# A change to a kernel

A Trainium2 kernel in raw Bass. Each change is traced through the code before it is run; then its result is given, and at the end why.

## The inputs

From the reference program:

~~~python
D_MODEL = 1024
BATCH = 1
SEQ = 256
DEPTH = 1
HEAD_DIM = 64
N_HEADS = D_MODEL // HEAD_DIM
MOBA_HEADS = N_HEADS // 2
DIL_HEADS = N_HEADS - MOBA_HEADS
MOBA_WIDTH = MOBA_HEADS * HEAD_DIM
DIL_WIDTH = DIL_HEADS * HEAD_DIM
MIX_WIDTH = MOBA_WIDTH + DIL_WIDTH
IN_WIDTH = 3 * MIX_WIDTH
MOBA_BLOCK = 256
MOBA_TOPK = 3
MOBA_Q_CHUNK = 32
DIL_PAIRS = ((128, 1), (512, 4), (2048, 16))
DIL_BLOCK = 128
REL_BUCKETS = 32
REL_MAX_EXACT = 16
REL_MAX_DIST = 2048
PEER_HEADS = 8
PEER_N_KEYS = 128
PEER_N_EXPERTS = PEER_N_KEYS * PEER_N_KEYS
PEER_TOPK = 16
PEER_DK = 128
PEER_CHUNK = 128
DEEPNORM_ALPHA = (2 * DEPTH) ** 0.25
DEEPNORM_BETA = (8 * DEPTH) ** -0.25
LN_EPS = 1e-5
NEG_INF = -1e30
kernel_name = "hybrid_moba_dilated_peer_block"
_drawn_inputs = setup_inputs
def setup_inputs(seed: int = 0) -> dict:
    key = jax.random.key(seed)
    ks = jax.random.split(key, 17)
    f32 = jnp.float32
    def nrm(k, shape, s):
        return jax.random.normal(k, shape, f32) * s
    beta = DEEPNORM_BETA
    col_scale = jnp.concatenate([
        jnp.ones((2 * MOBA_WIDTH,), f32), jnp.full((MOBA_WIDTH,), beta, f32),
        jnp.ones((2 * DIL_WIDTH,), f32), jnp.full((DIL_WIDTH,), beta, f32)])
    return {
        "x": nrm(ks[0], (BATCH, SEQ, D_MODEL), 1.0),
        "c": nrm(ks[1], (BATCH, D_MODEL), 1.0),
        "w_ada": nrm(ks[2], (DEPTH, D_MODEL, 6 * D_MODEL), 0.2 * D_MODEL ** -0.5),
        "b_ada": nrm(ks[3], (DEPTH, 6 * D_MODEL), 0.01),
        "w_in": nrm(ks[4], (DEPTH, D_MODEL, IN_WIDTH), D_MODEL ** -0.5) * col_scale,
        "rel_bias": nrm(ks[5], (N_HEADS, REL_BUCKETS), 0.2),
        "gn_moba": 1.0 + nrm(ks[6], (DEPTH, MOBA_WIDTH), 0.02),
        "gn_dil": 1.0 + nrm(ks[7], (DEPTH, DIL_WIDTH), 0.02),
        "w_out": nrm(ks[8], (DEPTH, MIX_WIDTH, D_MODEL), beta * MIX_WIDTH ** -0.5),
        "ln1_g": 1.0 + nrm(ks[9], (DEPTH, D_MODEL), 0.02),
        "ln1_b": nrm(ks[10], (DEPTH, D_MODEL), 0.02),
        "w_q_peer": nrm(ks[11], (DEPTH, D_MODEL, PEER_HEADS * PEER_DK), D_MODEL ** -0.5),
        "sub_keys": nrm(ks[12], (DEPTH, 2, PEER_N_KEYS, PEER_DK // 2), (PEER_DK // 2) ** -0.5),
        "peer_u": nrm(ks[13], (DEPTH, PEER_N_EXPERTS, D_MODEL), beta * D_MODEL ** -0.5),
        "peer_v": nrm(ks[14], (DEPTH, PEER_N_EXPERTS, D_MODEL), beta),
        "ln2_g": 1.0 + nrm(ks[15], (DEPTH, D_MODEL), 0.02),
        "ln2_b": nrm(ks[16], (DEPTH, D_MODEL), 0.02),
    }
def setup_inputs(seed=0):
    import zlib
    import numpy as np
    out = dict(_drawn_inputs(seed))
    spreads = {}
    factors = {'gn_moba': 11.416, 'gn_dil': 12.071, 'ln2_g': 8.351, 'ln2_b': 8.225}
    for name, (base, spread) in spreads.items():
        noise = np.random.default_rng([zlib.crc32(name.encode()), seed]).standard_normal(out[name].shape)
        drawn = base * np.exp(spread * noise) if base else spread * noise
        out[name] = __import__('jax').numpy.asarray(drawn.astype(out[name].dtype))
    for name, factor in factors.items():
        out[name] = (out[name] * factor).astype(out[name].dtype)
    return out
~~~

## The kernel

This version passes the check below. Parts that the changes do not touch are left out, as marked.

~~~python
import math
from contextlib import ExitStack
import numpy as np
import concourse.bass as bass
from concourse import mybir
F32 = mybir.dt.float32
I32 = mybir.dt.int32
U32 = mybir.dt.uint32
ALU = mybir.AluOpType
ACT = mybir.ActivationFunctionType
AX = mybir.AxisListType
P = 128
D = 1024
T = 256
NT = T // P
KC = D // P
HD = 64
NH = 16
CH = 512
BUCKETS = 32
ROW = 384
# ... lines 22 to 27 left out
TOPK = 16
SLOTS = PH * TOPK
PAIR = 2 * TOPK
TURNS = SLOTS // PAIR
RING = 8
WRING = 4
TAKEN = -3e38
# ... lines 35 to 84 stand in the diff
    out = [("dot", i)]
    if i < len(HEAD1):
        out += [("piece", 1, j) for j in HEAD1[i]]
    head, j = divmod(i - TOPK // 2, TOPK)
    if head >= 0 and head + 2 < NT * PH and j < PIECES:
        out += [("piece", head + 2, j)]
    out += BESIDE.get(i, [])
    if i >= SLOTS:
        out += {SLOTS + 3: [("ln2a", 0)], SLOTS + 7: [("ln2b", 0)], SLOTS + 10: [("ln2c", 0, n) for n in range(2)]}.get(i, [])
    if i == FOLD:
        out += [("fold",)]
    return out + ([("slot", i - LAG)] if i >= LAG else [])
PLAN += [step for i in range(NT * SLOTS) for step in gather_steps(i)]
PLAN += [("slot", NT * SLOTS - LAG + i) for i in range(LAG)]
# ... lines 99 to 107 stand in the diff
RING_ROUND = [RING_AT[:i].count(r) for i, r in enumerate(RING_AT)]
RING_BEFORE = [max((j for j in range(i) if RING_AT[j] == r), default=None) for i, r in enumerate(RING_AT)]
PE_SLOTS = [i for i in range(NT * SLOTS) if i not in BY_DVE]
def unit_heads(u):
    t, g, par, half = UNITS[u]
    b0, n = (0, 4) if t == 0 else (2 * half, 2)
    return b0, n, 8 * g + 4 * par + b0
class Steps:
    def __init__(self, eng, sem):
        self.eng, self.sem, self.n = eng, sem, 0
    def then(self, ins):
        ins.then_inc(self.sem, 1)
        self.n = self.n + 1
    def settle(self):
        self.eng.wait_ge(self.sem, self.n)
def build(nc, A, out):
    ctx = ExitStack()
    with ctx:
        def sb(name, shape, dt=F32):
            return ctx.enter_context(nc.sbuf_tensor(name, shape, dt))
        def sem(name):
            return ctx.enter_context(nc.semaphore(name))
# ... lines 130 to 132 left out
        xT = xT_y[:].rearrange("p (k t) -> p k t", k=KC)
        y = xT_y[:].rearrange("p (t c) -> p t c", t=NT)
        hT_yT = sb("hT_yT", [P, KC * T])
        hT = hT_yT[:].rearrange("p (k t) -> p k t", k=KC)
        x = sb("x", [P, NT, D])
        QT_h2T = sb("QT_h2T", [P, KC * T])
        QT = QT_h2T[:].rearrange("p (b t) -> p b t", b=KC)
# ... lines 140 to 143 left out
        V_x1 = sb("V_x1", [P, NT, D])
# ... lines 145 to 147 left out
        toep = T_h2[:].rearrange("p (h k) -> p h k", h=NH)
        h2_0 = sb("h2_0", [P, D])
        yT = [part.rearrange("p (k c) -> p k c", k=KC) for part in (h2_0[:], hT_yT[:, 0:D])]
        h2 = (h2_0[:], T_h2[:, 0:D])
        mod = sb("mod", [P, 4, D])
        lnw = sb("lnw", [P, 4, D])
        diag = sb("diag", [P, DIAGS, P])
        places = [wring[:, n] for n in range(WRING)] + [tile[:].rearrange("p r (k n) -> p (r k) n", n=CH) for tile in (lnw,)]
        places += [H_s[:].rearrange("p (k n) -> p k n", n=CH)]
        ln1 = H_s[:, NT * D:].rearrange("p (r c) -> p r c", r=2)
        patches = [H_s[:, 0:2 * D].rearrange("p (k n) -> p k n", n=CH), xT_y[:, D:2 * D].rearrange("p (k n) -> p k n", n=CH), V_x1[:, 1:2, 0:CH],
                   diag[:].rearrange("p (r i) c -> p r (i c)", r=1)]
        patch_of = [(i, k) for i, patch in enumerate(patches) for k in range(patch.shape[1])]
# ... lines 161 to 167 stand in the diff
        probT = probs[:, 2 * CH:].rearrange("p (u k) -> p u k", u=2)
        halves["low"] = (probs[:], xT_y[:])
        onehot = probT[0:BUCKETS, 0, 0:ROW]
        maskrow = probT[0:NH, 1, 0:ROW]
        biasrow = prob[0:NH, 0, 0:ROW]
        relT = sb("relT", [BUCKETS, NH])
        consts = sb("consts", [P, P + TOPK])
        ident, iota = consts[:, 0:P], consts[:, P:P + TOPK]
        ones = sb("ones", [P, P])
        cin = sb("cin", [P, KC])
        ctanh = sb("ctanh", [P, KC])
        cact = sb("cact", [P, KC])
        badac = sb("badac", [P, 2 * KC])
        modc = sb("modc", [P, 2 * KC])
# ... lines 182 to 204 left out
        e_all = sb("e_all", [P, NT * SLOTS], I32)
        g_all = sb("g_all", [P, NT * SLOTS])
        pre = sb("pre", [P, PAIR])
        gel = sb("gel", [P, PAIR])
        weight = sb("weight", [P, PAIR])
        bank = [ctx.enter_context(nc.psum_tensor(f"bank{i}", [P, CH], F32))[:] for i in range(8)]
# ... lines 211 to 224 stand in the diff
        sq_ready = sem("sq_ready")
        mean_ready, std_ready = sem("mean_ready"), sem("std_ready")
        inverse_ready, h2_ready, rows2_ready = sem("inverse_ready"), sem("h2_ready"), sem("rows2_ready")
        set_ready = sem("set_ready")
        dve_step, act_step = sem("dve_step"), sem("act_step")
        best_ready, bexp_ready, e_ready, g_ready = sem("best_ready"), sem("bexp_ready"), sem("e_ready"), sem("g_ready")
        slot_in = [sem(f"slot_in{i}") for i in range(RING)]
        slot_done, half_done, dve_slot_done, weight_ready = sem("slot_done"), sem("half_done"), sem("dve_slot_done"), sem("weight_ready")
        dots_ready, diag_ready = sem("dots_ready"), sem("diag_ready")
        f_taken, out_ready, out_done = sem("f_taken"), sem("out_ready"), sem("out_done")
        def tile_sum(t):
            return (bank[STEP_BANKS:], bank[:2])[t]
        def spent(eng, i):
            if i in BY_DVE:
                eng.wait_ge(dve_slot_done, BY_DVE.index(i) + 1)
            else:
                eng.wait_ge(slot_done, PE_SLOTS.index(i) + 1)
        def filled(eng, step):
            b, n = PLACE[step]
            eng.wait_ge(bank_full[b], n + 1)
            return bank[b]
        def freed(step):
            return bank_free[PLACE[step][0]]
        def settle_bank(eng, step):
# ... lines 249 to 255 stand in the diff
            arrived(eng, n, 1)
            return places[W_PLACES[n]]
        def query_weights(eng, t, i):
            if t == 0 and i < 2:
                return lambda k, w=chunk(eng, ("q", 0)): w[:, k, :]
            part = "low" if i < 2 else "high"
            eng.wait_ge(wq_in[part], 32)
            w = [half.rearrange("p (k n) -> p k n", n=CH) for half in halves[part]]
            return lambda k: w[k // (KC // 2)][:, k % (KC // 2), :]
# ... lines 265 to 271 stand in the diff
            sp.dma_start(cin[:], A["c"]).then_inc(c_in, 16)
            def load(key, halves=(0, 1)):
                n = CHUNK[key]
                src = A["w"][n].rearrange("p (k n) -> p k n", k=KC)
# ... lines 276 to 299 stand in the diff
            load(("in", 4))
            filled(sp, ("qk", 1, 1))
            load(("ada", 6))
            summed(sp, 4)
# ... lines 304 to 314 stand in the diff
            load(("ada", 10))
            filled(sp, ("qk", 3, 1))
# ... lines 317 to 329 stand in the diff
            sp.wait_ge(rows2_ready, 1)
            load_half("high", 1)
            settle_bank(sp, ("S", 7))
            load_half("high", 0)
            filled(sp, ("PV", len(UNITS) - 1))
            load_half("low", 0)
            for g in range(2):
                filled(sp, ("wo", 1, g, 1))
            sp.dma_start(lnw[0:1].rearrange("p r c -> p (r c)"), A["ln"]).then_inc(lnw_in, 16)
            filled(sp, ("yT", 1, 0))
            filled(sp, ("yT", 1, 1))
            sp.wait_ge(sq_ready, 2)
            filled(sp, ("q", 0, 3))
            load_half("low", 1)
            for t in range(NT):
                for n in range(2):
                    half = slice(CH * n, CH * n + CH)
                    sp.wait_ge(out_ready, 2 * t + n + 1)
                    sp.dma_start(out[0, P * t:P * t + P, half], V_x1[:, t, half]).then_inc(out_done, 16)
            sp.wait_ge(out_done, 16 * 2 * NT)
        @block.tensor
        def _(pe):
            def open_bank(step):
                b, n = PLACE[step]
                if n:
                    pe.wait_ge(bank_free[b], n)
                return bank[b], bank_full[b]
            def product(dst, lhs, rhs, n=KC):
                for k in range(n):
                    last = nc.tensor.matmul(dst, lhs(k), rhs(k), start=(k == 0), stop=(k == n - 1))
                return last
            def slot(i):
                t, s = divmod(i, SLOTS)
                m = PE_SLOTS.index(i)
                pe.wait_ge(diag_ready, m + 1)
                for n in range(2):
                    last = nc.tensor.matmul(tile_sum(t)[n], diag[:, m % DIAGS, :],
                                            ring[:, RING_AT[i], D + CH * n:D + CH * n + CH],
                                            start=(s == 0), stop=(s == SLOTS - 1))
# ... lines 369 to 389 stand in the diff
            for step in PLAN:
                kind = step[0]
                if kind == "fold":
                    pe.wait_ge(dve_slot_done, len(BY_DVE))
                    for n in range(2):
                        nc.tensor.matmul(tile_sum(0)[n], ident, dve_sum[:, CH * n:CH * n + CH], start=False, stop=False)
# ... lines 396 to 442 stand in the diff
                    product(dst[:], lambda k: hT[:, k, P * t:P * t + P], lambda k: w[:, k, :]).then_inc(full, 1)
                elif kind == "lnb":
                    r, n = step[1:]
                    pe.wait_ge(lnw_in, 16)
                    nc.tensor.matmul(dst[:], ones[0:1, :], lnw[0:1, r, CH * n:CH * n + CH], start=True, stop=True).then_inc(full, 1)
                elif kind == "modrow":
                    pe.wait_ge(set_ready, 1)
                    pe.wait_ge(acc_ready, step[1] + 5)
                    nc.tensor.matmul(dst[:], ones[:], acc[:, step[1] % 4, :], start=True, stop=True).then_inc(full, 1)
                elif kind == "S":
                    t, g, par, half = UNITS[step[1]]
                    b0, n, _ = unit_heads(step[1])
# ... lines 455 to 459 left out
                    for j in range(n):
                        last = nc.tensor.matmul(dst[:, keys * j:keys * j + keys], QT[r, 4 * g + b0 + j, P * t:P * t + P],
                                                KT[r, 4 * g + b0 + j, 0:keys], start=True, stop=True)
                    last.then_inc(full, 1)
                elif kind == "Tr":
                    pe.wait_ge(exp_ready, step[1] + 1)
                    pe.wait_ge(consts_in, 32)
                    for j in range(4):
                        last = nc.tensor.transpose(dst[:, P * j:P * j + P], prob[:, step[1] % 2, P * j:P * j + P], ident)
                    last.then_inc(full, 1)
                elif kind == "PV":
                    t, g, par, half = UNITS[step[1]]
                    b0, n, _ = unit_heads(step[1])
# ... lines 473 to 475 left out
                    for j in range(n):
                        c = D // 2 * g + P * (b0 + j) + HD * par
                        for kt in range(t + 1):
                            at = P * ((t + 1) * j + kt)
                            last = nc.tensor.matmul(dst[:, HD * j:HD * j + HD], probT[:, step[1] % 2, at:at + P],
                                                    V_x1[:, kt, c:c + HD], start=(kt == 0), stop=(kt == t))
                    last.then_inc(full, 1)
                elif kind == "yT":
# ... lines 484 to 487 left out
                    for j in range(4):
                        last = nc.tensor.transpose(dst[:, P * j:P * j + P], y[:, t, P * (4 * g + j):P * (4 * g + j) + P], ident)
# ... lines 490 to 495 left out
                elif kind == "hT":
                    t, i = step[1:]
                    pe.wait_ge(h2_ready, t + 1)
                    for j in range(4):
                        last = nc.tensor.transpose(dst[:, P * j:P * j + P], h2[t][:, P * (4 * i + j):P * (4 * i + j) + P], ident)
# ... lines 501 to 512 left out
                elif kind == "s":
# ... lines 514 to 517 left out
                    for j in range(2):
                        last = nc.tensor.matmul(dst[:, P * j:P * j + P], query_T(t, i)[r, j, :], skT[r, :], start=True, stop=True)
                    last.then_inc(full, 1)
        @block.scalar
        def _(act):
# ... lines 523 to 540 left out
            def weigh(i):
# ... lines 542 to 547 left out
                ins = nc.scalar.mul(weight[:, r:r + 1], gel[:, r:r + 1], g_all[:, i:i + 1])
                if i in BY_DVE:
                    ins.then_inc(weight_ready, 1)
# ... lines 551 to 560 left out
            def evacuate(step, dst, src):
                nc.scalar.copy(dst, src).then_inc(freed(step), 1)
            def deviation(i, z):
# ... lines 564 to 568 left out
                nc.scalar.activation(lnst[:, i, 4:5], lnst[:, i, 3:4], ACT.Sqrt, bias=epsc[:], scale=1.0 / D).then_inc(std_ready, 1)
            for step in PLAN:
                kind = step[0]
                if kind == "madd":
                    m = step[1]
                    src = filled(act, ("modrow", m))
                    part = mod[:, m // 2, CH * (m % 2):CH * (m % 2) + CH]
                    if m // 2 == SH2:
                        evacuate(("modrow", m), part, src[:])
                    else:
                        nc.scalar.activation(part, src[:], ACT.Identity, bias=ones[:, 0:1]).then_inc(freed(("modrow", m)), 1)
                elif kind == "qk":
# ... lines 581 to 591 stand in the diff
                    keys = P * (t + 1)
                    act.wait_ge(negmax_ready, step[1] + 1)
                    for j in range(n):
                        part = prob[:, step[1] % 2, keys * j:keys * j + keys]
                        last = nc.scalar.activation(part, part, ACT.Exp, bias=negmax[:, step[1], j:j + 1],
                                                    accum_out=psum_p[:, step[1], j:j + 1])
                    last.then_inc(exp_ready, 1)
                elif kind == "Tr":
                    if step[1] >= 2:
                        b, n = PLACE[("PV", step[1] - 2)]
                        act.wait_ge(bank_full[b], n + 1)
                    evacuate(step, probT[:, step[1] % 2, :], filled(act, step)[:])
                elif kind == "ny":
# ... lines 605 to 613 left out
                    nc.scalar.activation(ystat[:, t, 1, :], ystat[:, t, 0, :], ACT.Sqrt, bias=epsc[:],
                                         scale=1.0 / CH).then_inc(sq_ready, 1)
# ... lines 616 to 627 left out
                elif kind == "s":
                    t, i, z = step[1:]
                    act.wait_ge(patch_read, 1)
# ... lines 631 to 641 left out
        def _(dve):
# ... lines 643 to 650 left out
            def add_residual(i, gate, f, res, z):
                halves = [slice(CH * n, CH * n + CH) for n in range(2)]
                own.settle()
                for n in range(2):
                    src, ready, taken = f[n]
# ... lines 656 to 663 left out
            def gate(t, g, n):
                half = slice(CH * n, CH * n + CH)
                src = filled(dve, ("wo", t, g, n))
# ... lines 667 to 680 left out
            def dot(i):
                r = RING_AT[i]
                dve.wait_ge(slot_in[r], 16 * (RING_ROUND[i] + 1))
                nc.vector.tensor_tensor_reduce(ring[:, r, 0:D], ring[:, r, 0:D], h2[i // SLOTS], 1.0, 0.0,
                                               ALU.mult, ALU.add, pre[:, i % PAIR:i % PAIR + 1]).then_inc(dots_ready, 1)
            def add_slot(i):
# ... lines 687 to 689 left out
                if m == 0:
                    filled(dve, ("v", 0, 1))
                    ins = nc.vector.tensor_scalar(dve_sum, values, weight[:, r:r + 1], None, ALU.mult)
                else:
                    dve.wait_ge(dve_slot_done, m)
                    ins = nc.vector.scalar_tensor_tensor(dve_sum, values, weight[:, r:r + 1], dve_sum, ALU.mult, ALU.add)
                ins.then_inc(dve_slot_done, 1)
            def route(head, piece):
# ... lines 698 to 701 left out
                here = slice(TOPK * head, TOPK * head + TOPK)
                own.settle()
                if piece == 0:
                    dve.wait_ge(consts_in, 32)
                    for z in range(2):
                        settle_bank(dve, ("s", t, h // 2, z))
                    for z in range(2):
                        own.then(nc.vector.max(v16[:, z, 0:8], both[:, z, :]))
                elif piece == 1:
                    for z in range(2):
                        own.then(nc.vector.match_replace(swork[:, z, :], v16[:, z, 0:8], both[:, z, :], TAKEN))
                    own.then(nc.vector.max_index(i16[:, 0, 0:8], v16[:, 0, 0:8], both[:, 0, :]))
                elif piece == 2:
                    for z in range(2):
# ... lines 716 to 721 stand in the diff
                    own.then(nc.vector.max_index(i16[:, 0, 8:16], v16[:, 0, 8:16], swork[:, 0, :]))
                elif piece == 4:
                    own.then(nc.vector.max(best[:, 0:8], cand[:, 0, :]))
                    own.then(nc.vector.max_index(i16[:, 1, 8:16], v16[:, 1, 8:16], swork[:, 1, :]))
                elif piece == 5:
                    own.then(nc.vector.match_replace(cand[:, 1, :], best[:, 0:8], cand[:, 0, :], TAKEN))
# ... lines 728 to 745 left out
                else:
                    nc.vector.scalar_tensor_tensor(e_all[:, here], eij[:, 0, :], float(NK), eij[:, 1, :],
                                                   ALU.mult, ALU.add).then_inc(e_ready, 1)
                    dve.wait_ge(bexp_ready, head + 1)
                    own.then(nc.vector.reciprocal(bsum[:, 1:2], bsum[:, 0:1]))
                    own.settle()
                    nc.vector.tensor_scalar(g_all[:, here], bexp[:], bsum[:, 1:2], None, ALU.mult).then_inc(g_ready, 1)
            for step in PLAN:
                kind = step[0]
                if kind == "bias":
                    dve.wait_ge(bias_in, 48)
                    src = filled(dve, step)
# ... lines 758 to 808 stand in the diff
                    b0, n, j0 = unit_heads(u)
                    keys = P * (t + 1)
# ... lines 811 to 817 stand in the diff
                    view = prob[:, u % 2, :].rearrange("p (j k) -> p j k", j=n)
                    nc.vector.scalar_tensor_tensor(view, src[:].rearrange("p (j k) -> p j k", j=n), SCALE,
                                                   toep[:, j0:j0 + n, 0:keys][:, :, ::-1], ALU.mult, ALU.add).then_inc(freed(step), 1)
                    settle_bank(dve, step)
                    nc.vector.tensor_reduce(negmax[:, u, 0:n], view, AX.X, ALU.max, negate=True).then_inc(negmax_ready, 1)
                elif kind == "PV":
                    u = step[1]
                    t, g, par, half = UNITS[u]
                    b0, n, _ = unit_heads(u)
# ... lines 827 to 829 left out
                    src = filled(dve, step)
                    dst = y[:, t, :].rearrange("p (g b z c) -> p g b z c", g=2, z=2, c=HD)[:, g, b0:b0 + n, par, :]
                    nc.vector.tensor_tensor(dst, src[:, 0:HD * n].rearrange("p (j c) -> p j c", j=n),
                                            prec[:, u, 0:n].unsqueeze(2).broadcast_to([P, n, HD]), ALU.mult).then_inc(freed(step), 1)
                elif kind == "xa":
                    t = step[1]
                    dve.wait_ge(x_in, 16)
# ... lines 837 to 846 left out
                elif kind == "rows2":
                    dve.wait_ge(ln1_in, 16)
# ... lines 849 to 854 left out
                    nc.vector.tensor_tensor(mod[:, SH2, :], mod[:, SH2, :], ln1[:, 1, :], ALU.add).then_inc(rows2_ready, 1)
                elif kind == "yT":
                    t, g = step[1:]
                    dve.wait_ge(gnsk_in, 32)
                    src = filled(dve, step)
# ... lines 860 to 964 left out
    feeds, A = {}, {}
# ... lines 966 to 968 left out
        A[name] = nc.dram_tensor(f"in_{name}", v.shape, mybir.dt.from_np(v.dtype), kind="ExternalInput").ap()
    A["scratch"] = nc.dram_tensor("scratch", (NH, ROW), F32, kind="Internal").ap()
# ... lines 971 to 974 left out
~~~

## The check

Each version is built for the chip and then run in the instruction-level simulator with its race detector on. The run must end, and the outputs must be finite and agree with the reference within bounds. A version can fail by a data race, a semaphore race, a deadlock, NaN or inf, wrong values, a read of memory that it has not written, or a refusal by the build. The simulator fills memory that was never written with NaN and refuses most reads of bytes that still belong to an earlier tile.

## Change 1, to the kernel above

~~~diff
--- before.py
+++ after.py
@@ -35,50 +35,52 @@
 DIAGS = 4
 PIECES = 12
 EXP_PIECE = 7
-STREAM = [("ada", 0), ("ada", 2), ("in", 0), ("ada", 1), ("ada", 3), ("in", 1), ("ada", 4), ("in", 2), ("in", 3), ("ada", 5),
+STREAM = [("ada", 0), ("in", 0), ("ada", 1), ("in", 1), ("ada", 2), ("ada", 3), ("in", 2), ("in", 3), ("ada", 4), ("ada", 5),
           ("in", 4), ("ada", 6), ("ada", 7), ("ada", 8), ("ada", 9), ("in", 5), ("out", 0), ("ada", 10), ("out", 1), ("q", 0),
           ("ada", 11), ("q", 1)]
+QUARTERS = 4
 LN_PLACE, H_PLACE = 4, 5
-W_PLACES = [0, 1, LN_PLACE, 2, 3, H_PLACE, 1, 0, 2, 3, LN_PLACE, H_PLACE, 1, 3, H_PLACE, 2, 1, 3, LN_PLACE, 3]
+W_PLACES = [0, LN_PLACE, 1, H_PLACE, 2, 3, 0, 2, 1, 3, LN_PLACE, H_PLACE, 1, 3, H_PLACE, 2, 1, 3, LN_PLACE, 3]
 W_ROUND = [W_PLACES[:n].count(place) for n, place in enumerate(W_PLACES)]
-W_ORDER = [0, 2, 1, 3, 4, 5, 6, 7, 8, 9, 10, 11]
-BY_PE = {2: (3, 7)}
+W_FIRST = [0, 2, 2, 2, 0, 0]
 NARROW = [4, 5, 6, 7, 0, 1]
 WIDE = [2, 3] + NARROW
-WIDE_FROM = 44
+WIDE_FROM = 36
 G1, SH2, SC2, G2 = range(4)
 UNITS = [(0, 0, 0, 0), (0, 0, 1, 0), (0, 1, 0, 0), (0, 1, 1, 0), (1, 1, 0, 0), (1, 1, 0, 1), (1, 1, 1, 0), (1, 1, 1, 1),
          (1, 0, 0, 0), (1, 0, 0, 1), (1, 0, 1, 0), (1, 0, 1, 1)]
 FIRST = (0, 1)
+AFTER_HEAD0 = [("piece", 1, j) for j in range(6)] + [("S", 5), ("PV", 4), ("v", 0, 1), ("gelu",)]
 PLAN = (
-    [("qkz", 0, 0), ("qkz", 0, 1), ("qkz", 1, 0), ("wsum", 0), ("bias",), ("qkz", 1, 1), ("modz", 0), ("warm", 2), ("modk", 2, 3), ("modp", 0), ("warm", 1),
-     ("modk", 2, 7), ("warm", 1), ("wsum", 2), ("modc", 0), ("qkh", 0, 0), ("qkh", 0, 1), ("wsum", 1), ("modp", 1),
-     ("qkh", 1, 0), ("wsum", 3), ("modc", 1), ("qkh", 1, 1), ("qk", 0, 0), ("qk", 0, 1), ("qk", 1, 0), ("qk", 1, 1), ("wsum", 4),
-     ("S", 0), ("S", 1), ("v", 0, 0), ("wsum", 5), ("qk", 2, 0), ("Tr", 0), ("Tr", 1), ("modrow", 0), ("madd", 0), ("PV", 0), ("PV", 1),
-     ("wsum", 6), ("qk", 2, 1), ("modrow", 1), ("madd", 1), ("wsum", 7), ("yT", 0, 0), ("qk", 3, 0), ("modrow", 2), ("madd", 2), ("wsum", 8),
-     ("modrow", 3), ("madd", 3), ("qk", 3, 1), ("wsum", 9), ("S", 2), ("S", 3), ("modrow", 4), ("madd", 4), ("v", 1, 0), ("wsum", 10),
-     ("modrow", 5), ("madd", 5), ("Tr", 2), ("Tr", 3), ("wo", 0, 0, 0), ("PV", 2), ("PV", 3), ("ny", 0),
-     ("wo", 0, 0, 1), ("yT", 0, 1), ("modrow", 6), ("xa", 0), ("wo", 0, 1, 0), ("wo", 0, 1, 1), ("rows2",), ("madd", 6), ("ln1a", 0),
-     ("v", 1, 1), ("ln1b", 0), ("wsum", 11), ("hT", 0, 0), ("hT", 0, 1), ("S", 4), ("q", 0, 0),
-     ("s", 0, 0, 0), ("s", 0, 0, 1), ("Tr", 4), ("modrow", 7)]
+    [("qkz", c, i) for c in range(2) for i in range(2)] + [("wsum", 0), ("bias",), ("warm",), ("modc", 0)]
+    + [step for h in range(QUARTERS - 1) for step in (
+        ("wsum", h + 1), ("qkh", h, 0, 0), ("qkh", h, 0, 1), ("qkh", h, 1, 0), ("modc", h + 1), ("qkh", h, 1, 1))]
+    + [("qk", 0, 0), ("qk", 0, 1), ("qk", 1, 0), ("qk", 1, 1),
+       ("S", 0), ("S", 1), ("v", 0, 0), ("wsum", 4), ("wsum", 5), ("qk", 2, 0), ("Tr", 0), ("Tr", 1), ("modrow", 0), ("madd", 0), ("PV", 0), ("PV", 1),
+       ("wsum", 6), ("qk", 2, 1), ("modrow", 1), ("madd", 1), ("yT", 0, 0), ("wsum", 7), ("qk", 3, 0), ("modrow", 2), ("madd", 2), ("wsum", 8),
+       ("modrow", 3), ("madd", 3), ("qk", 3, 1), ("wsum", 9), ("S", 2), ("S", 3), ("modrow", 4), ("madd", 4), ("v", 1, 0), ("wsum", 10),
+       ("modrow", 5), ("madd", 5), ("Tr", 2), ("Tr", 3), ("wo", 0, 0, 0), ("PV", 2), ("PV", 3), ("ny", 0),
+       ("wo", 0, 0, 1), ("yT", 0, 1), ("xa", 0), ("wo", 0, 1, 0), ("wo", 0, 1, 1), ("rows2",), ("ln1a", 0),
+       ("v", 1, 1), ("ln1b", 0), ("wsum", 11), ("hT", 0, 0), ("hT", 0, 1), ("S", 4), ("q", 0, 0), ("wsumb", 11),
+       ("s", 0, 0, 0), ("s", 0, 0, 1), ("modrow", 6), ("Tr", 4), ("madd", 6), ("modrow", 7)]
     + [("piece", 0, j) for j in range(EXP_PIECE + 1)]
     + [("q", 0, 1), ("s", 0, 1, 0), ("s", 0, 1, 1)]
     + [("piece", 0, j) for j in range(EXP_PIECE + 1, PIECES)]
-    + [("madd", 7), ("S", 5), ("PV", 4), ("v", 0, 1), ("gelu",)]
+    + [("madd", 7)] + AFTER_HEAD0
 )
-HEAD1 = [(0,), (1, 2), (3,), (4, 5), (6,), (7,), (8,), (9, 10), (11,)]
+HEAD1 = [(6,), (7,), (8,), (9,), (10,), (11,)]
 LAG = 2
-BY_DVE = [i for i in range(16, 112) if i % 16 in (2, 4, 5, 12)]
+BY_DVE = [i for i in range(16, 112) if i % 16 in (2, 4, 5)]
 FOLD = 114
 BESIDE = {
-    1: [("vcopy", 0, 1)], 5: [("Tr", 5)], 7: [("PV", 5)],
-    8: [("S", 6), ("S", 7)], 10: [("Tr", 6), ("Tr", 7)], 12: [("PV", 6), ("PV", 7)], 13: [("yT", 1, 1)],
-    14: [("S", 8), ("S", 9)], 16: [("Tr", 8), ("Tr", 9)], 18: [("PV", 8), ("PV", 9)],
-    20: [("S", 10), ("S", 11)], 22: [("Tr", 10), ("Tr", 11)], 24: [("PV", 10), ("PV", 11)], 25: [("ny", 1)], 26: [("yT", 1, 0)],
-    27: [("q", 0, 2)], 29: [("s", 0, 2, 0)], 30: [("s", 0, 2, 1)], 31: [("wo", 1, 1, 1)], 33: [("wo", 1, 1, 0)], 34: [("xa", 1)],
-    36: [("wo", 1, 0, 1)], 38: [("wo", 1, 0, 0)], 39: [("ln1a", 1)], 41: [("ln1b", 1)], 44: [("hT", 1, 0)], 45: [("hT", 1, 1)],
-    52: [("q", 0, 3)], 54: [("s", 0, 3, 0)], 55: [("s", 0, 3, 1)], 62: [("q", 1, 2)], 68: [("q", 1, 3)], 74: [("q", 1, 0)], 80: [("q", 1, 1)],
-    116: [("x1", 0)], 119: [("x1", 1)],
+    0: [("Tr", 5)], 2: [("PV", 5)],
+    3: [("S", 6), ("S", 7)], 5: [("Tr", 6), ("Tr", 7)], 7: [("PV", 6), ("PV", 7)], 9: [("S", 8), ("S", 9), ("yT", 1, 1)],
+    11: [("Tr", 8), ("Tr", 9)], 13: [("PV", 8), ("PV", 9)],
+    15: [("S", 10), ("S", 11)], 17: [("Tr", 10), ("Tr", 11)], 19: [("PV", 10), ("PV", 11)], 20: [("ny", 1)], 21: [("yT", 1, 0)],
+    22: [("wo", 1, 1, 1)], 24: [("wo", 1, 1, 0)], 25: [("xa", 1)], 26: [("wo", 1, 0, 1)], 28: [("wo", 1, 0, 0)], 29: [("ln1a", 1)],
+    31: [("ln1b", 1)], 32: [("q", 0, 2)], 34: [("s", 0, 2, 0)], 35: [("s", 0, 2, 1)], 37: [("hT", 1, 0)], 38: [("hT", 1, 1)],
+    44: [("q", 0, 3)], 46: [("s", 0, 3, 0)], 47: [("s", 0, 3, 1)], 52: [("q", 1, 2)], 116: [("x1", 0)], 119: [("x1", 1)],
+    60: [("q", 1, 3)], 68: [("q", 1, 0)], 76: [("q", 1, 1)],
 } | {84 + 2 * i + z: [("s", 1, i, z)] for i in range(4) for z in range(2)} | {96 + 2 * j: [("lnb", j // 2, j % 2)] for j in range(8)}
 def gather_steps(i):
     turn, s = divmod(i, TOPK)
@@ -99,9 +101,9 @@
 PLAN += [("ln2a", 1), ("ln2b", 1), ("ln2c", 1, 0), ("ln2c", 1, 1)]
 CHUNK = {key: n for n, key in enumerate(STREAM)}
 STEP_BANKS = 6
-NO_FILL = ("qkz", "qkh", "modz", "modp", "modk", "warm", "vcopy", "gelu", "ny", "xa", "rows2", "ln1a", "ln1b", "x1", "piece", "madd", "wsum", "dot", "slot", "fold", "ln2a", "ln2b", "ln2c")
+NO_FILL = ("qkz", "qkh", "warm", "wsumb", "gelu", "ny", "xa", "rows2", "ln1a", "ln1b", "x1", "piece", "madd", "wsum", "dot", "slot", "fold", "ln2a", "ln2b", "ln2c")
 FILLS = [s for s in PLAN if s[0] not in NO_FILL]
-APART = [("bias",), ("modc", 0)] + [("wo", 0, 1, n) for n in range(2)]
+APART = [("bias",)] + [("modc", h) for h in range(QUARTERS)] + [("wo", 0, 1, n) for n in range(2)]
 PLACE = {s: (n % STEP_BANKS, n // STEP_BANKS) for n, s in enumerate(s for s in FILLS if s not in APART)}
 PLACE |= {s: (STEP_BANKS + n % 2, n // 2) for n, s in enumerate(APART)}
 RING_AT = [(NARROW[i % len(NARROW)] if i < WIDE_FROM else WIDE[(i - WIDE_FROM) % RING]) for i in range(NT * SLOTS)]
@@ -161,7 +163,7 @@
         halves = {"high": (T_h2[:, NT * D:], H_s[:, NT * D:])}
         acc = sb("acc", [P, 4, CH])
         dve_sum = hT_yT[:, D:2 * D]
-        nought = acc[0:1, 3, :]
+        nought = acc[:, 3, :]
         probs = sb("probs", [P, 4 * CH])
         qT_first = [acc[:, 1 - i, 0:2 * P].rearrange("p (h c) -> p h c", h=2) for i in range(2)]
         prob = probs[:, 0:2 * CH].rearrange("p (u k) -> p u k", u=2)
@@ -211,14 +213,17 @@
         bank_full = [sem(f"bank_full{i}") for i in range(len(bank))]
         bank_free = [sem(f"bank_free{i}") for i in range(len(bank))]
         w_in = [[sem(f"w_in{i}_{z}") for z in range(2)] for i in range(len(places))]
-        c_in, badac_in, bias_in, xT_in, consts_in, x_in, rows_in, ln1_in, gnsk_in = (sem(n) for n in (
-            "c_in", "badac_in", "bias_in", "xT_in", "consts_in", "x_in", "rows_in", "ln1_in", "gnsk_in"))
+        c_in, badac_in, bias_in, consts_in, x_in, rows_in, ln1_in, gnsk_in = (sem(n) for n in (
+            "c_in", "badac_in", "bias_in", "consts_in", "x_in", "rows_in", "ln1_in", "gnsk_in"))
         lnw_in = sem("lnw_in")
+        xT_in = [sem(f"xT_in{i}") for i in range(2)]
+        first_in = [sem(f"first_in{i}") for i in range(QUARTERS)]
+        quarter_in = [[sem(f"quarter_in{c}_{h}") for h in range(QUARTERS)] for c in range(2)]
         rows_zero = sem("rows_zero")
         patch_read = sem("patch_read")
         patch_in = [sem(f"patch_in{i}") for i in range(len(patches))]
         wq_in = {"high": sem("wq_high_in"), "low": sem("wq_low_in")}
-        biasrow_out, hankel_in = sem("biasrow_out"), sem("hankel_in")
+        biasrow_out, hankel_in = sem("biasrow_out"), [sem(f"hankel_in{g}") for g in range(2)]
         tanh_ready, cact_ready, hT_ready = sem("tanh_ready"), sem("cact_ready"), sem("hT_ready")
         acc_ready = sem("acc_ready")
         negmax_ready, exp_ready = sem("negmax_ready"), sem("exp_ready")
@@ -249,7 +254,7 @@
             b, n = PLACE[step]
             eng.wait_ge(bank_free[b], n + 1)
         def arrived(eng, n, z):
-            eng.wait_ge(w_in[W_PLACES[n]][z], 16 * (W_ROUND[n] + 1))
+            eng.wait_ge(w_in[W_PLACES[n]][z], 16 * (W_ROUND[n] + W_FIRST[W_PLACES[n]]))
         def chunk(eng, key):
             n = CHUNK[key]
             arrived(eng, n, 0)
@@ -265,7 +270,7 @@
         def query_T(t, i):
             return qT_first[i] if t == 0 and i < 2 else qT[:, t, 2 * i:2 * i + 2]
         def summed(eng, c):
-            eng.wait_ge(acc_ready, W_ORDER.index(c) + 1)
+            eng.wait_ge(acc_ready, c + 1)
         block = ctx.enter_context(nc.Block())
         @block.sync
         def _(sp):
@@ -276,24 +281,47 @@
                 for z in halves:
                     half = slice(KC // 2 * z, KC // 2 * (z + 1))
                     sp.dma_start(places[W_PLACES[n]][:, half], src[:, half]).then_inc(w_in[W_PLACES[n]][z], 16)
-            load(("ada", 0))
-            load(("ada", 2))
-            sp.dma_start(xT, A["xT"].rearrange("p (k t) -> p k t", k=KC)).then_inc(xT_in, 16)
-            load(("in", 0), (0,))
-            load(("ada", 1))
-            load(("ada", 3))
-            load(("in", 1), (0,))
-            load(("in", 0), (1,))
-            load(("in", 1), (1,))
+            def load_modulation(h):
+                dst = places[W_PLACES[CHUNK[("ada", h)]]]
+                pieces = range(0, KC, 2) if h == 0 else range(0, KC, 4)
+                for k in pieces:
+                    rows = slice(k, k + pieces.step)
+                    done = first_in[k // 2] if h == 0 else w_in[W_PLACES[CHUNK[("ada", h)]]][k // 4]
+                    for part in range(2):
+                        src = A["w"][CHUNK[("ada", 2 * part + h // 2)]].rearrange("p (k n) -> p k n", k=KC)
+                        here, there = slice(T * part, T * part + T), slice(T * (h % 2), T * (h % 2) + T)
+                        sp.dma_start(dst[:, rows, here], src[:, rows, there]).then_inc(done, 16)
+            def load_quarter(c, h):
+                n = CHUNK[("in", c)]
+                rows = slice(2 * h, 2 * h + 2)
+                src = A["w"][n].rearrange("p (k n) -> p k n", k=KC)
+                sp.dma_start(places[W_PLACES[n]][:, rows], src[:, rows]).then_inc(quarter_in[c][h], 16)
+            def load_bias(g):
+                shifts = bass.AP(A["scratch"].tensor, 1 + NH // 2 * g * ROW, [[1, P], [ROW, NH // 2], [1, T]])
+                sp.dma_start(toep[:, NH // 2 * g:NH // 2 * (g + 1)], shifts).then_inc(hankel_in[g], 16)
+            xT_src = A["xT"].rearrange("p (k t) -> p k t", k=KC)
+            load_modulation(0)
+            sp.dma_start(xT[:, 0:2], xT_src[:, 0:2]).then_inc(xT_in[0], 16)
+            load_quarter(0, 0)
+            load_modulation(1)
+            load_quarter(1, 0)
+            sp.dma_start(xT[:, 2:KC], xT_src[:, 2:KC]).then_inc(xT_in[1], 16)
+            load_quarter(0, 1)
+            load_modulation(2)
+            load_quarter(1, 1)
+            load_quarter(0, 2)
+            load_modulation(3)
+            load_quarter(1, 2)
+            load_quarter(0, 3)
+            load_quarter(1, 3)
             sp.wait_ge(biasrow_out, 16)
-            shifts = bass.AP(A["scratch"].tensor, 1, [[1, P], [ROW, NH], [1, T]])
-            sp.dma_start(toep, shifts).then_inc(hankel_in, 16)
-            filled(sp, ("modc", 0))
-            load(("ada", 4))
+            load_bias(0)
             summed(sp, 0)
             load(("in", 2))
-            summed(sp, 1)
+            summed(sp, 2)
             load(("in", 3))
+            load(("ada", 4))
+            load_bias(1)
             summed(sp, 3)
             load(("ada", 5))
             filled(sp, ("qk", 0, 1))
@@ -304,11 +332,11 @@
             load(("ada", 7))
             summed(sp, 5)
             load(("ada", 8))
-            sp.dma_start(x[:], A["x"].rearrange("(t p) c -> p t c", p=P)).then_inc(x_in, 16)
             summed(sp, 6)
             load(("ada", 9))
             filled(sp, ("qk", 2, 1))
             load(("in", 5))
+            sp.dma_start(x[:], A["x"].rearrange("(t p) c -> p t c", p=P)).then_inc(x_in, 16)
             summed(sp, 7)
             load(("out", 0))
             summed(sp, 8)
@@ -317,13 +345,13 @@
             load(("out", 1))
             summed(sp, 9)
             sp.wait_ge(hT_ready, KC)
+            sp.dma_start(ln1.rearrange("p r c -> p (r c)"), A["ln"][:, 0:2 * D].broadcast_to([P, 2 * D])).then_inc(ln1_in, 16)
+            summed(sp, 10)
+            load(("q", 0))
             last = A["w"][CHUNK[("ada", 11)]].rearrange("p (k n) -> p k n", k=KC)
             for i, patch in enumerate(patches):
                 n = patch_of.index((i, 0))
                 sp.dma_start(patch, last[:, n:n + patch.shape[1]]).then_inc(patch_in[i], 16)
-            sp.dma_start(ln1.rearrange("p r c -> p (r c)"), A["ln"][:, 0:2 * D].broadcast_to([P, 2 * D])).then_inc(ln1_in, 16)
-            summed(sp, 10)
-            load(("q", 0))
             def load_half(part, z):
                 n = CHUNK[("q", 1 if part == "high" else 0)]
                 sp.dma_start(halves[part][z], A["w"][n, :, 2 * D * z:2 * D * z + 2 * D]).then_inc(wq_in[part], 16)
@@ -369,21 +397,19 @@
                     if s == SLOTS - 1 and n == 0:
                         last.then_inc(half_done, 1)
                 last.then_inc(slot_done, 1)
-            def column_sums(dst, c, opened):
-                summed(pe, c)
-                for j in range(4):
-                    last = nc.tensor.matmul(dst[:, 4 * c + j:4 * c + j + 1], acc[:, c, P * j:P * j + P], ones[:, 0:1],
-                                            start=not opened, stop=not opened or (c == 2 and j == 3))
-                return last
-            def projection(dst, c, i, parts):
+            def projection(dst, c, i, quarters):
                 n = CHUNK[("in", (0, 1, 3, 4)[c])]
                 w = places[W_PLACES[n]]
+                per = KC // QUARTERS
                 for j in range(2):
-                    for k in range(KC // 2 * parts[0], KC // 2 * (parts[-1] + 1)):
-                        if i == 0 and j == 0 and k % (KC // 2) == 0:
-                            arrived(pe, n, 2 * k // KC)
-                        if c == 0 and i == 0 and j == 0:
-                            pe.wait_ge(hT_ready, k + 1)
+                    for k in range(per * quarters[0], per * (quarters[-1] + 1)):
+                        if i == 0 and j == 0:
+                            if c < 2 and k % per == 0:
+                                pe.wait_ge(quarter_in[c][k // per], 16)
+                            if c >= 2 and k % (KC // 2) == 0:
+                                arrived(pe, n, 2 * k // KC)
+                            if c == 0:
+                                pe.wait_ge(hT_ready, k + 1)
                         last = nc.tensor.matmul(dst[:, T * j:T * j + T], w[:, k, P * (2 * i + j):P * (2 * i + j) + P],
                                                 hT[:, k, :], start=(k == 0 and c >= 2), stop=(k == KC - 1 and (j == 1 or c >= 2)))
                 return last
@@ -396,47 +422,34 @@
                 if kind == "slot" and step[1] not in BY_DVE:
                     i = step[1]
                     if i == 0:
-                        for step_apart in APART:
+                        for step_apart in APART[-2:]:
                             settle_bank(pe, step_apart)
                     if i == SLOTS:
                         for b in range(2):
                             pe.wait_ge(bank_free[b], sum(1 for place in PLACE.values() if place[0] == b))
                     slot(i)
-                if kind == "modp":
-                    pe.wait_ge(set_ready, 1)
-                    dst = bank[PLACE[("modc", 0)][0]] if step[1] == 0 else open_bank(("modc", 1))[0]
-                    column_sums(dst, step[1], step[1] == 0)
-                if kind == "modz":
-                    nc.tensor.matmul(open_bank(("modc", 0))[0][:, 0:2 * KC], nought[:, 0:P], nought[:, 0:2 * KC], start=True, stop=False)
-                if kind == "warm":
-                    w = places[W_PLACES[CHUNK[("ada", 0)]]]
-                    arrived(pe, CHUNK[("ada", 0)], 0)
-                    for _ in range(step[1]):
-                        nc.tensor.matmul(bank[STEP_BANKS - 1][:, 0:T], ones[:], w[:, 0, 0:T], start=True, stop=True)
-                if kind == "modk":
-                    c, k = step[1:]
-                    n = CHUNK[("ada", c)]
-                    arrived(pe, n, 2 * k // KC)
-                    pe.wait_ge(cact_ready, 1)
-                    for j in range(4):
-                        nc.tensor.matmul(bank[PLACE[("modc", 0)][0]][:, 4 * c + j:4 * c + j + 1], places[W_PLACES[n]][:, k, P * j:P * j + P],
-                                         cact[:, k:k + 1], start=False, stop=False)
                 if kind == "qkz":
                     pe.wait_ge(set_ready, 1)
-                    nc.tensor.matmul(open_bank(("qk",) + step[1:])[0], nought[:, 0:P], nought, start=True, stop=False)
+                    nc.tensor.matmul(open_bank(("qk",) + step[1:])[0], ones[:], nought, start=True, stop=False)
+                if kind == "warm":
+                    nc.tensor.matmul(bank[PLACE[("modc", 0)][0]], ones[:], nought, start=True, stop=True)
                 if kind == "qkh":
-                    projection(bank[PLACE[("qk",) + step[1:]][0]], *step[1:], (0,))
+                    h, c, i = step[1:]
+                    projection(bank[PLACE[("qk", c, i)][0]], c, i, (h,))
                 if kind in NO_FILL:
                     continue
-                dst, full = open_bank(step) if kind != "modc" and (kind != "qk" or step[1] >= 2) else (bank[PLACE[step][0]], bank_full[PLACE[step][0]])
+                dst, full = open_bank(step) if kind != "qk" or step[1] >= 2 else (bank[PLACE[step][0]], bank_full[PLACE[step][0]])
                 if kind == "bias":
                     pe.wait_ge(bias_in, 48)
                     nc.tensor.matmul(dst[0:NH, 0:ROW], relT[:], onehot, start=True, stop=True).then_inc(full, 1)
                 elif kind == "modc":
-                    column_sums(dst, 2 + step[1], step[1] == 0).then_inc(full, 1)
+                    summed(pe, step[1])
+                    for j in range(4):
+                        last = nc.tensor.matmul(dst[:, j:j + 1], acc[:, step[1], P * j:P * j + P], ones[:, 0:1], start=True, stop=True)
+                    last.then_inc(full, 1)
                 elif kind == "qk":
                     c, i = step[1:]
-                    projection(dst, c, i, (1,) if c < 2 else (0, 1)).then_inc(full, 1)
+                    projection(dst, c, i, range(QUARTERS)[-1:] if c < 2 else range(QUARTERS)).then_inc(full, 1)
                 elif kind == "v":
                     g, t = step[1:]
                     w = chunk(pe, ("in", 2 + 3 * g))
@@ -581,11 +594,11 @@
                     c, i = step[1:]
                     dst = (QT, KT)[c % 2][:, 4 * (c // 2) + 2 * i:4 * (c // 2) + 2 * i + 2, :]
                     evacuate(step, dst, filled(act, step)[:].rearrange("p (j t) -> p j t", j=2))
-                elif (kind == "v" and step[1:] != (0, 1)) or kind == "vcopy":
+                elif kind == "v":
                     g, t = step[1:]
                     if t == 1 and g == 0:
                         summed(act, 11)
-                    evacuate(("v", g, t), V_x1[:, t, CH * g:CH * g + CH], filled(act, ("v", g, t))[:])
+                    evacuate(step, V_x1[:, t, CH * g:CH * g + CH], filled(act, step)[:])
                 elif kind == "S":
                     t = UNITS[step[1]][0]
                     _, n, _ = unit_heads(step[1])
@@ -716,6 +729,8 @@
                         own.then(nc.vector.max(v16[:, z, 8:16], swork[:, z, :]))
                     own.then(nc.vector.max_index(i16[:, 1, 0:8], v16[:, 1, 0:8], both[:, 1, :]))
                 elif piece == 3:
+                    if head == 0:
+                        filled(dve, ("modrow", 6))
                     own.then(nc.vector.tensor_tensor(cand[:, 0, :].rearrange("p (i j) -> p i j", i=TOPK),
                                                      v16[:, 0, :].unsqueeze(2).broadcast_to(square),
                                                      v16[:, 1, :].unsqueeze(1).broadcast_to(square), ALU.add))
@@ -758,51 +773,58 @@
                     nc.vector.tensor_tensor(biasrow[:, ::-1], src[0:NH, 0:ROW], maskrow, ALU.add).then_inc(freed(step), 1)
                 elif kind == "modc":
                     h = step[1]
-                    dve.wait_ge(badac_in, 16)
-                    src = filled(dve, step)
-                    here = [tile.rearrange("p (s h k) -> p s h k", s=2, h=2)[:, :, h, :] for tile in (modc[:], src[:, 0:2 * KC], badac[:])]
-                    nc.vector.tensor_tensor(*here, ALU.add).then_inc(freed(step), 1)
+                    per = KC // QUARTERS
+                    if h == 0:
+                        dve.wait_ge(badac_in, 16)
+                        own.then(nc.vector.tensor_scalar(badac[:, KC:], badac[:, KC:], 1.0, None, ALU.add))
+                        own.settle()
+                    src = filled(dve, step)[:, 0:2 * per].rearrange("p (s k) -> p s k", s=2)
+                    here = [tile[:].rearrange("p (s k) -> p s k", s=2)[:, :, per * h:per * h + per] for tile in (modc, badac)]
+                    nc.vector.tensor_tensor(here[0], src, here[1], ALU.add).then_inc(freed(step), 1)
                     settle_bank(dve, step)
-                    own.then(nc.vector.tensor_scalar(here[0][:, 1], here[0][:, 1], 1.0, None, ALU.add))
-                    own.settle()
-                    dve.wait_ge(xT_in, 16)
-                    for k in range(KC // 2 * h, KC // 2 * (h + 1)):
+                    dve.wait_ge(xT_in[min(h, 1)], 16)
+                    for k in range(per * h, per * (h + 1)):
                         nc.vector.tensor_scalar(hT[:, k, :], xT[:, k, :], modc[:, KC + k:KC + k + 1], modc[:, k:k + 1],
                                                 ALU.mult, ALU.add).then_inc(hT_ready, 1)
-                elif kind == "wsum":
+                elif kind in ("wsum", "wsumb"):
                     c = step[1]
                     n = CHUNK[("ada", c)]
                     patched = c == 11
-                    if patched:
-                        dve.wait_ge(patch_in[0], 16)
-                    else:
-                        w = places[W_PLACES[n]]
-                        arrived(dve, n, 0)
-                    if c >= 4:
-                        filled(dve, ("modc", c % 2) if c < 8 else ("modrow", c - 8))
-                    dve.wait_ge(cact_ready, 1)
                     part = acc[:, c % 4, :]
-                    first = patches[0][:, 0, :] if patched else w[:, 0, :]
-                    if c < 4:
-                        own.then(nc.vector.tensor_scalar(part, first, cact[:, 0:1], None, ALU.mult))
-                    else:
-                        dve.wait_ge(rows_in, 16)
-                        row = mod[:, (c - 4) // 2, CH * (c % 2):CH * (c % 2) + CH]
-                        own.then(nc.vector.scalar_tensor_tensor(part, first, cact[:, 0:1], row, ALU.mult, ALU.add))
-                    ks = [k for k in range(1, KC) if k not in BY_PE.get(c, ())]
+                    ks = range(KC // 2) if step == ("wsum", 11) else range(KC // 2, KC) if kind == "wsumb" else range(KC)
+                    if kind == "wsum":
+                        if c >= 4:
+                            filled(dve, ("modc", c % 4) if c < 8 else ("modrow", c - 8))
+                        dve.wait_ge(cact_ready, 1)
                     for k in ks:
-                        if patched and patch_of[k][1] == 0:
-                            dve.wait_ge(patch_in[patch_of[k][0]], 16)
-                        if not patched and k == KC // 2:
-                            arrived(dve, n, 1)
+                        if patched:
+                            i, r = patch_of[k]
+                            row = patches[i][:, r, :]
+                            if r == 0:
+                                dve.wait_ge(patch_in[i], 16)
+                        else:
+                            row = places[W_PLACES[n]][:, k, :]
+                            if c == 0 and k % 2 == 0:
+                                dve.wait_ge(first_in[k // 2], 32)
+                            if c > 0 and k % (KC // 2) == 0:
+                                arrived(dve, n, 2 * k // KC)
+                        if k == 0 and c < 4:
+                            own.then(nc.vector.tensor_scalar(part, row, cact[:, 0:1], None, ALU.mult))
+                            continue
+                        if k == 0:
+                            dve.wait_ge(rows_in, 16)
+                            before = mod[:, (c - 4) // 2, CH * (c % 2):CH * (c % 2) + CH]
+                        else:
+                            own.settle()
+                            before = part
+                        ins = nc.vector.scalar_tensor_tensor(part, row, cact[:, k:k + 1], before, ALU.mult, ALU.add)
+                        if k == KC - 1:
+                            ins.then_inc(acc_ready, 1)
+                        else:
+                            own.then(ins)
+                    if step == ("wsum", 11):
                         own.settle()
-                        if patched and patch_of[k] == (1, 0):
-                            dve.sem_inc(patch_read, 1)
-                        row = patches[patch_of[k][0]][:, patch_of[k][1], :] if patched else w[:, k, :]
-                        ins = nc.vector.scalar_tensor_tensor(part, row, cact[:, k:k + 1], part, ALU.mult, ALU.add)
-                        if k != ks[-1]:
-                            own.then(ins)
-                    ins.then_inc(acc_ready, 1)
+                        dve.sem_inc(patch_read, 1)
                 elif kind == "S":
                     u = step[1]
                     t, g, par, half = UNITS[u]
@@ -811,7 +833,8 @@
                     src = filled(dve, step)
                     if u == 0:
                         dve.wait_ge(biasrow_out, 16)
-                        dve.wait_ge(hankel_in, 16)
+                    if t == 0 and par == 0:
+                        dve.wait_ge(hankel_in[g], 16)
                     if u >= 2:
                         b, m = PLACE[("Tr", u - 2)]
                         dve.wait_ge(bank_full[b], m + 1)
~~~

### Trace

1. Hunks in order.
- Constants: `STREAM`, `W_PLACES` reordered; `W_FIRST`, `QUARTERS` added; `WIDE_FROM` becomes 36. `PLAN`, `HEAD1`, `BY_DVE`, `BESIDE` rescheduled.
- `NO_FILL`/`APART`: four `modc` steps in banks 6 and 7.
- `nought` grows to `acc[:, 3, :]`, 128 partitions.
- - Semaphores: `xT_in`, `hankel_in` become lists; `first_in`, `quarter_in` are added as lists.
- SP: modulation chunks packed by quarter, `in` 0/1 by quarter, bias in two halves, x/ln1/patch loads moved.
- PE: `column_sums`, `modp`, `modk`, `modz` removed; `warm`, `qkz`, `qkh`, `modc` rewritten.
- ACT: `vcopy` gone. DVE: `modc`, `wsum`/`wsumb`, piece 3 and the S waits changed.

2. Do places and counts agree? Occupants are: place 0 ada0,in2; place 1 ada1,ada4,ada7,out0; place 2 ada2,in3,in5; place 3 ada3,ada5,ada8,ada10,q0; place 4 in0,in4,out1; place 5 in1,ada6,ada9. `arrived` waits `16 * (W_ROUND[n] + W_FIRST[...])`. Packed ada1 puts two DMAs on each `w_in[1][z]`, giving 32, and its wait is 16*(0+2)=32. ada4 waits 48, ada7 64, out0 80. ada0 counts on `first_in`, so in2 is the first on `w_in[0]` and waits 16. in4 and ada6 wait 16, since in0 and in1 use `quarter_in`. q0 waits 16*(4+2)=96 against 32+4*16. The counts are exact.

3. Is each place free when reloaded? in2 follows `summed(sp, 0)`. in3 (place 2) and ada4 (place 1) follow `summed(sp, 2)`, which implies sum 1. ada5 follows sum 3. in4 follows `filled(sp, ("qk", 0, 1))`, the last reader of in0. ada6 follows qk(1,1), ada7 sum 4, ada8 sum 5, ada9 sum 6, in5 qk(2,1), out0 sum 7, ada10 sum 8, out1 qk(3,1), q0 sum 10. Since each wait is on a full count and later loads come after consumption, early increments cannot satisfy another load's wait.

4. Does the packing match the sums? For h=3: part 0 reads ada 1, columns 256..511; part 1 reads ada 3, same columns. These fill destination columns 0:256 and 256:512. PE then forms j=0,1 as shift k=6,7 and j=2,3 as scale k=6,7. DVE views `src[:, 0:4]` as (s=2,k=2) and writes `modc` at columns 6,7 and 14,15. For h=0 they are 0,1 and 8,9. `badac[:, KC:]` gets its 1.0 once, under `if h == 0`, then `own.settle()`. The addition has one PSUM input, which VectorE permits.

5. ada0 arrival: pieces k=0,2,4,6 each place two 16s on `first_in[k // 2]`; DVE waits 32 at even k. For h>0, k=0,4 go to z=0,1; DVE waits at k=0 and 4. Covered.

6. PSUM places. APART gives bias (6,0), modc0 (7,0), modc1 (6,1), modc2 (7,1), modc3 (6,2), wo(0,1,0) (7,2), wo(0,1,1) (6,3). `open_bank` waits for each preceding round's release. `warm` writes bank 7 without a wait: it is round 0, after bias, and PE's own modc0 follows in order. No DVE reader exists until modc0's full increment. Slot 0 settles `APART[-2:]`, precisely the last user of 7 and of 6.

7. Accumulation in the qk banks: qk(0,0),(0,1),(1,0),(1,1) get places 0..3 round 0. `qkz` writes zeros over all 512 columns with start=True, setting the bits; every following `projection` for c<2 has start=False. Quarters 0, 1, 2 then 3 give k 0..7 once. No other start=True reaches those banks before evacuation. The four `modc` matmuls share a bank, each start/stop, and clearing bits does not alter finished columns.

8. Who zeroes the larger `nought`? The memset line is left out; PE waits `set_ready`, and `nought` names the full slice. Could wsum 3 overwrite `acc[:, 3, :]` while PE reads it? DVE runs modc 0 first, whose `filled` follows `qkz` and `warm` in PE order. MATMULs complete in program order according to the Trainium skill's TensorE page. That orders it.

9. hT handshakes: modc h increments `hT_ready` by 2. qkh(0,0,0) waits 1 and 2; qkh(1,0,0) waits 3 and 4; final qk(0,0) waits 7 and 8. c=1 and i=1 follow on PE. `quarter_in[c][k // per]` is awaited at i=0,j=0 and covers i=1. modc(h+1) sits ahead of qkh(h,1,1) but needs only wsum(h+1), so no cycle forms.

10. acc reuse: wsum c=4..7 waits modc c%4; c=8..11 waits modrow c-8, all earlier in PLAN. `qT_first` overwrites acc rows 1 and 0, last read on PE by modrow 5 and 4, both before q(0,0).

11. Split sum 11: patch rows are H_s k=0..3, xT_y k=4,5, V_x1 k=6, diag k=7. `wsum` takes 0..3, settles and raises `patch_read`; ACT's scores wait for it. `wsumb` settles before k=4 and only k=7 increments `acc_ready` to 12. `summed(act, 11)` guards the V_x1 overwrite by v(0,1). Does PV 4's write of y tile 1 race k=4,5? They are settled before k=7 issues. The patch DMAs follow `hT_ready` 8 and sum 10, later than sum 9 which frees H_s.

12. modrow 6 now follows s(0,0,1). Its place is (3,6), previous hT(0,0). DVE piece 3 of head 0 waits for it before writing `cand`; modrow 6 does not depend on that piece. The declaration of `cand`, and the waits in rows2 and xa, are left out.

13. Bias halves: g=1 starts at 1+8*384 and reaches at most 1+15*384+127+255=6143, below 6144. Units 0 and 2 wait `hankel_in[0]` and `[1]` before first use of heads 0..7 and 8..15.

14. Attention order: S(6),S(7) at 3 follow Tr(4), and Tr(5) at 0; Tr(6),Tr(7) at 5 follow PV(4), and PV(5) at 2. S(8),S(9) at 9 follow Tr(6),(7); S(10),(11) at 15 follow Tr(8),(9). yT(1,1) follows PV(7). SP's q halves wait on S 7, last PV, wo(1,g,1), q(0,3), all before their consumers q(0,2) at 32 or q(1,0) at 68.

15. Routing: head 1 runs pieces 0..5 before gathers and 6..11 at i=0..5; head 2 starts at 8. Head 4 starts at 40 after s(0,2) at 34,35; head 6 at 72 after 46,47. The last `BY_DVE` is 101, added at 103, before fold 114. Ring: i=36,37 take 2,3 and 38 takes 4, last used by 30. wo(1,0,0), last reader of out0, moved from 38 to 28, as `WIDE_FROM` moved 44 to 36. The gather waits are left out.

16. Bank reuse late on: s(0,2,1) takes bank 4 after wo(1,1,1), and hT(1,0) bank 5 after wo(1,1,0), both after ln1a at 29. Tile 1 waits for the generic totals of banks 0 and 1.

17. No printed line fails. The riskiest new access is the patched sum sharing memory with scores and V, closed by `dve.sem_inc(patch_read, 1)` after `own.settle()` and by `summed(act, 11)`. Residual risk is in unseen aliases around `cand` and the gather. The forecast is a pass.

Verdict before the run: it passes the check (chance of passing: 82 in 100).

### Result

The version passed the check. It also gave the right result on a Trainium2 chip.

## Why change 1 passed

A near version deadlocked:

~~~text
DeadlockException: Deadlock detected!
simulate(): machine quiescent with 19 timeline(s) still parked — deadlock:
  core 0 I-110: parked on SemWait { wait: SyncWait { sync_type: semaphore, id: 165, ant_name: Some("acc_ready"), wait_mode: sem_ge_imm, wait_value: Some(7), wait_reg: None }, receive_overhead_ns: 0 }
  core 0 I-1847: parked on SemWait { wait: SyncWait { sync_type: semaphore, id: 100, ant_name: Some("bank_full0"), wait_mode: sem_ge_imm, wait_value: Some(2), wait_reg: None }, receive_overhead_ns: 8 }
[cut]
~~~

From that version to this one:

~~~diff
--- before.py
+++ after.py
@@ -43,5 +43,5 @@
 W_PLACES = [0, LN_PLACE, 1, H_PLACE, 2, 3, 0, 2, 1, 3, LN_PLACE, H_PLACE, 1, 3, H_PLACE, 2, 1, 3, LN_PLACE, 3]
 W_ROUND = [W_PLACES[:n].count(place) for n, place in enumerate(W_PLACES)]
-W_FIRST = [2, 2, 2, 2, 0, 0]
+W_FIRST = [0, 2, 2, 2, 0, 0]
 NARROW = [4, 5, 6, 7, 0, 1]
 WIDE = [2, 3] + NARROW
~~~

The break was closest in the arrival count of chunk `("in", 2)`, the second occupant of place 0. Rule, from the code: `arrived` waits for `16 * (W_ROUND[n] + W_FIRST[W_PLACES[n]])`, which must equal what the DMAs into that place add to its `w_in` pair.

The first occupant, `("ada", 0)`, adds nothing there, since `load_modulation(0)` increments `first_in`. So after `("in", 2)` loads, each half's semaphore stands at 16. `W_ROUND` is 1 for it, and `W_FIRST[0] = 0` gives 16*(1+0) = 16. The packed chunks in places 1, 2 and 3 add 32 per half, hence their 2.

The near version had `W_FIRST[0] = 2`, so PE would wait for 48 at `("v", 0, 0)`. No other load goes to place 0, so 48 never comes. That fill is bank 0, round 1, and the message shows a wait for `bank_full0` at 2, likely ACT's evacuation of it. PE likewise never reaches the probability transposes and `("PV", 0)`. DVE therefore stops before `("wsum", 6)`, and `acc_ready` at 7, likely SP's `summed(sp, 6)`, stays unmet. The PE wait itself is not in the uncut part of the message.

The trace in hindsight. The forecast was right. Step 2 decided it: it separated chunks counted on `first_in` and `quarter_in` from those on `w_in`, and got 16 for in2, 48 for ada4, 96 for q0; all recount exactly. Step 12 rests partly on left-out lines (where `cand` lies), step 15 on the unseen gather waits and ring aliases, and step 8 on the unseen memset of `nought`. The clean run settles these doubts for the simulator; the separate chip run gave the right result, though it does not show each ordering by itself.

To carry over. When the first load of a reused buffer moves to another semaphore or is split into more DMAs, recount for each place the increments its own semaphore really receives, and compare them with every later occupant's wait value.
